# A change to a kernel

A Trainium2 kernel in raw Bass. Each change is traced through the code before it is run; then its result is given, and at the end why.

## The inputs

From the reference program:

~~~python
D_MODEL = 1024
BATCH = 1
SEQ = 512
DEPTH = 2
DEC_BATCH = 8
DEC_SEQ = 1
PAST_LEN = 1024
PAGE_SIZE = 128
N_EVEN = (DEPTH + 1) // 2
N_ODD = DEPTH // 2
POOL_WIDTH = D_MODEL // 2
POOL_GROUPS = 4
POOL_GROUP_DIM = POOL_WIDTH // POOL_GROUPS
POOL_WINDOWS = (2, 4, 8, 16)
POOL_STATE = max(POOL_WINDOWS) - 1
RET_HEADS = 4
RET_QK_DIM = 64
RET_V_DIM = (D_MODEL - POOL_WIDTH) // RET_HEADS
RET_CHUNK = 128
ROPE_BASE = 10000.0
RET_QK = RET_HEADS * RET_QK_DIM
RET_V = RET_HEADS * RET_V_DIM
AB_IN = POOL_WIDTH + 2 * RET_QK + 2 * RET_V
FOX_HEADS = 16
FOX_HEAD_DIM = D_MODEL // FOX_HEADS
FOX_BLOCK = 128
FOX_IN = 3 * D_MODEL + FOX_HEADS
N_MEM = 256
MEM_HEADS = 4
MEM_HEAD_DIM = D_MODEL // MEM_HEADS
N_GROUPS = 4
EXPERTS_PER_GROUP = 4
N_EXPERTS = N_GROUPS * EXPERTS_PER_GROUP
EXPERT_HIDDEN = D_MODEL // 4
TOP_K_FINE = 2
DEEPNORM_ALPHA = (2 * DEPTH) ** 0.25
DEEPNORM_BETA = (8 * DEPTH) ** -0.25
LN_EPS = 1e-5
kernel_name = 'hybrid_pool_retention_fox_hmoe_step'
~~~

The reference program's inputs, by name, type and shape:

~~~text
x_prompt: float32 [1, 512, 1024]
x_sample: float32 [8, 1, 1024]
mem_prompt: float32 [1, 256, 1024]
state_pool: float32 [1, 8, 15, 512]
state_ret: float32 [1, 8, 4, 64, 128]
cache_fox_k: float32 [1, 80, 128, 16, 64]
cache_fox_v: float32 [1, 80, 128, 16, 64]
cache_fox_logf: float32 [1, 80, 128, 16]
cache_mem_k: float32 [2, 8, 256, 4, 256]
cache_mem_v: float32 [2, 8, 256, 4, 256]
page_table: int32 [8, 8]
ln_g: float32 [2, 3, 1024]
ln_b: float32 [2, 3, 1024]
ab_w_in: float32 [1, 1024, 2048]
pool_w: float32 [1, 4, 128, 128]
pool_scale: float32 [1, 512]
ret_gn_g: float32 [1, 512]
ab_w_o: float32 [1, 1024, 1024]
fox_w_in: float32 [1, 1024, 3088]
fox_b_f: float32 [1, 16]
fox_w_o: float32 [1, 1024, 1024]
mem_wq: float32 [2, 1024, 1024]
mem_wkv: float32 [2, 1024, 2048]
mem_wo: float32 [2, 1024, 1024]
moe_w_gc: float32 [2, 1024, 4]
moe_b_gc: float32 [2, 4]
moe_w_gf: float32 [2, 4, 1024, 4]
moe_b_gf: float32 [2, 4, 4]
moe_w_up: float32 [2, 16, 1024, 256]
moe_w_gate: float32 [2, 16, 1024, 256]
moe_w_down: float32 [2, 16, 256, 1024]
~~~

## The kernel

This version passes the check below. Parts that the changes do not touch are left out, as marked.

~~~python
from contextlib import ExitStack
import numpy as np
import concourse.bass as bass
from concourse import mybir
P = 128
D = 1024
KT = D // P
SEQ = 512
NS = 8
T = SEQ + NS
HALF = T // 2
NCH = SEQ // P
NMEM = 256
NT = NCH + 1
ALPHA = float(4 ** 0.25)
EPS = 1e-5
BW = 256
RING = 4
PAGES = 8
# ... lines 20 to 26 stand in the diff
        return [(m, h) for m in range(tiles) for h in range(2)]
    if kind == "halved":
# ... lines 29 to 39 stand in the diff
        nb = 0
        for name, tiles, kind in PHASES:
            self.start[name], self.block0[name] = len(self.seq), nb
# ... lines 43 to 48 stand in the diff
        for name, m, h in self.seq:
            e = evac_engine(name, m, h)
            n[e] += 1
            self.count.append((e, n[e]))
    def groups(self, name):
        s = self.start[name]
        return [(g, m, h) for g, (nm, m, h) in enumerate(self.seq) if nm == name]
# ... lines 56 to 74 left out
        self.start, self.count = {}, []
        n = {"A": 0, "V": 0}
        for name, k, engines in TRANSPOSES:
# ... lines 78 to 84 left out
PROJ = Projections()
TR = Transposes()
MOE_PER_SLOT = NBLK // 2
def constants():
    c, at = [], {}
    def put(name, a):
        a = np.asarray(a, np.float32)
        full = np.zeros((P, a.shape[1]), np.float32)
        full[:a.shape[0]] = a
        at[name] = (sum(x.shape[1] for x in c), a.shape[1])
        c.append(full)
# ... lines 96 to 108 left out
    pos = np.concatenate([np.arange(SEQ), np.full(NS, 1024)]).astype(f)
# ... lines 110 to 120 left out
    win = np.zeros((120, 4 * NS))
# ... lines 122 to 148 left out
def build(nc, a, o):
# ... lines 150 to 157 left out
    with ctx:
# ... lines 159 to 161 left out
        def S(name):
            if name not in sems:
                sems[name] = ctx.enter_context(nc.semaphore(name))
            return sems[name]
        W = sb("W", [P, 8, 2048])
        X = sb("X", [P, KT, T])
        BIG = sb("BIG", [P, 2 * KT * T])
        O = sb("O", [P, KT, T])
        TMP = sb("TMP", [P, KT, T])
        TOK = sb("TOK", [P, NT * D])
        MKV = sb("MKV", [P, 4 * D])
        CS = sb("CS", [P, CONST.shape[1]])
        PRM = sb("PRM", [P, 104])
        EX = sb("EX", [P, 1040])
        SM = sb("SM", [P, 1104])
        BT = sb("BT", [P, 1808], bf16)
# ... lines 178 to 182 left out
        def bank(i, n=1):
            return PS[:, i * 512:(i + n) * 512]
        def cst(name, rows=P):
            s, n = CONST_AT[name]
            return CS[0:rows, s:s + n]
        def view(t, start, *dims):
            n = int(np.prod(dims))
            flat = t[:, start:start + n]
            if len(dims) == 1:
                return flat
            names = "abcd"[:len(dims)]
            return flat.rearrange(f"p ({' '.join(names)}) -> p {' '.join(names)}", **dict(zip(names[1:], dims[1:])))
        def bc(ap, axis, n):
            return ap.unsqueeze(axis).to_broadcast(list(ap.shape[:axis]) + [n] + list(ap.shape[axis:]))
        TMPF = TMP[:, :, :].rearrange("p a b -> p (a b)")
        OF = O[:, :, :].rearrange("p a b -> p (a b)")
        HT_ = view(BIG, 0, 16, T)
        ident = cst("ident")
        ident16 = CS[0:16, CONST_AT["ident"][0]:CONST_AT["ident"][0] + 16]
        ones = cst("ones")
        U = view(TMPF, 0, 4, 536)
        ROPE_T = view(TMPF, 2144, 2, HALF)
        QDEC = view(TMPF, 2664, 2, SEQ)
        W1 = view(MKV, 0, 4, 536)
        W2 = view(MKV, 2144, 3, 536)
        DIFF = view(BIG, 12 * T, 4, T)
        K_TOK = view(TOK, 0, NCH, 256)
        V_TOK = view(TOK, 1024, NCH, 512)
        SC = view(TOK, 3072, 2, 512)
        KVS = view(TOK, 4096, 768)
# ... lines 213 to 223 stand in the diff
        XGT = view(BIG, 2048, 2, KT, P)
        HID = view(BIG, 4096, 2, 256)
        HIDT = view(BIG, 4608, 2, 2, P)
        YB = view(BIG, 5120, 2, D)
        LNG, LNB = view(MKV, 0, D), view(MKV, D, D)
        XT = view(TOK, 0, NT, D)
# ... lines 230 to 240 left out
        IDENT_B, CAUSAL_B, SEL_B = BT[:, 0:P], BT[:, P:2 * P], BT[0:96, 2 * P:2 * P + 16]
        C3 = BT[0:96, 272:272 + SEQ]
# ... lines 243 to 267 left out
        Wl = [W[:, s, :].rearrange("p (k n) -> p k n", k=KT) for s in range(6)]
# ... lines 269 to 272 left out
        def wait_evac(eng, count):
            e, n = count
            eng.wait_ge(S("proj_A" if e == "A" else "proj_V"), n)
        def wait_out(eng, name, half=None, tiles=range(24)):
            av, vv = PROJ.out(name, half, tiles)
            if av:
                eng.wait_ge(S("proj_A"), av)
            if vv:
                eng.wait_ge(S("proj_V"), vv)
# ... lines 282 to 295 left out
        def arrived(n):
            s_ = PROJ.slot[n]
            c = sum(1 for k in range(n + 1) if PROJ.slot[k] == s_)
            return S(f"w_in{s_}"), 16 * (c + (MOE_PER_SLOT if n >= FIRST1 else 0))
# ... lines 300 to 303 left out
        def _(sp):
            sp.dma_start(X[:, :, :], a["x"]).then_inc(S("ld_x"), 16)
            def load(n):
                name = [p[0] for p in PHASES if PROJ.block0[p[0]] <= n][-1]
                prev = PROJ.before(n)
# ... lines 309 to 332 left out
            def memory_keys(l, s_):
                for j in range(4):
                    sp.dma_start(sample(j), a["mem_kt"][l, 4 * s_ + j]).then_inc(S(f"page{2 * j}"), 16)
            def memory_values(l, s_):
                for j in range(4):
                    dst = sample(j).rearrange("p (c n) -> p c n", c=2)
                    sp.dma_start(dst, a["cache_mem_v"][l, 4 * s_ + j].rearrange("(c p) n -> p c n", p=P)).then_inc(S(f"page{2 * j}"), 16)
            def expert(l, j, q, e):
                if j is not None:
                    sp.wait_ge(S("gu_acc"), j - 1 + NBLK * l)
                for half in range(2):
                    sp.dma_start(W[:, 3 * q + half, :], a["moe_w_gu"][l, half, bass.ds(e, 1)].rearrange("e p n -> p (e n)")).then_inc(S(f"w_in{3 * q + half}"), 16)
                if j is not None:
                    sp.wait_ge(S("dn_acc"), (j - 1) * 2 + 2 * NBLK * l)
                sp.dma_start(W[:, 3 * q + 2, :], a["moe_w_down"][l, bass.ds(e, 1)].rearrange("e p n -> p (e n)")).then_inc(S(f"w_in{3 * q + 2}"), 16)
            for l in range(2):
                if l == 0:
                    for n in range(2):
                        load(n)
# ... lines 352 to 357 stand in the diff
                else:
                    for n in range(FIRST1, FIRST1 + RING):
                        load(n)
                    sp.wait_ge(S("ld_prm"), 64)
                    sp.wait_ge(S("gu_acc"), NBLK)
                    sp.wait_ge(S("dn_acc"), 2 * NBLK)
# ... lines 364 to 388 left out
                sp.wait_ge(S("mqk"), 2 * l + 1)
                memory_keys(l, 1)
                sp.wait_ge(S("mqk"), 2 * l + 2)
                memory_values(l, 0)
                sp.wait_ge(S("mpv"), 2 * l + 1)
                memory_values(l, 1)
                sp.wait_ge(S("proj_acc"), PROJ.released(PROJ.block0[f"mo{l}"] + 3))
                sp.wait_ge(S("blocks_known"), l + 1)
                for q in range(2):
                    if q == 1:
                        sp.wait_ge(S("gx0"), 16 * (1 + NBLK // 2 * l))
                    e = sp.value_load(EB[0:1, q:q + 1], min_val=0, max_val=NE - 1)
                    expert(l, None, q, e)
                with sp.Fori(1, NBLK // 2) as i:
                    for q in range(2):
                        e = sp.value_load(EB[0:1, bass.ds(i * 2 + q, 1)], min_val=0, max_val=NE - 1)
                        expert(l, i * 2 + q, q, e)
        @block.tensor
# ... lines 407 to 428 stand in the diff
                    e, c = TR.count[n - 2]
                    pe.wait_ge(S("tr_" + e), c)
                for c0, src in parts:
                    k, m = src.shape[0], src.shape[1]
                    last = nc.tensor.transpose(bank(4 + n % 2)[0:m, c0:c0 + k], src, ident[0:k, 0:k])
                last.then_inc(S("tr_acc"), 1)
            def ln_mean(q, h):
                pe.wait_ge(S("ln_sum"), 2 * q + 1)
                mm(bank(6)[:, 0:HALF], cst("meanD"), XSUM).then_inc(S("ln_mean"), 1)
# ... lines 438 to 441 left out
            def ln_var(q, h):
# ... lines 443 to 445 left out
                mm(bank(7)[:, 0:HALF], cst("meanD"), XSUM).then_inc(S("ln_var"), 1)
            def ln_hooks(q, name, h, p0, p1):
                return {p0: lambda: ln_mean_after(q, name, h), p1: lambda: ln_var(q, h)}
# ... lines 449 to 457 left out
            def to_rows(name, src, tiles=range(NT)):
                for t in tiles:
# ... lines 460 to 493 stand in the diff
                cols = slice(c * P, (c + 1) * P)
                if c >= 1:
                    pe.wait_ge(S("ret_p"), 2 * c)
                for h in (0, 2, 1, 3):
                    r = slice(64 * (h % 2), 64 * (h % 2) + 64)
                    last = mm(bank(6 - h % 2)[:, (h // 2) * P:(h // 2 + 1) * P], HT_[r, 2 + h // 2, cols], HT_[r, h // 2, cols])
                last.then_inc(S("ret_sc"), 1)
                if c >= 1:
                    pe.wait_ge(S("ret_state"), 2 * c)
                for h in range(4):
# ... lines 504 to 509 stand in the diff
                for h in (0, 2, 1, 3):
                    r = slice(64 * (h % 2), 64 * (h % 2) + 64)
                    o_ = bank(7 - 4 * (h % 2))[:, (h // 2) * P:(h // 2 + 1) * P]
                    last = mm(o_, V_TOK[:, c, h * P:(h + 1) * P], SC[:, c % 2, h * P:(h + 1) * P], True, c == 0)
# ... lines 514 to 519 stand in the diff
            for b in range(NS):
                for h in range(4):
                    r = slice(64 * (h % 2), 64 * (h % 2) + 64)
# ... lines 523 to 534 stand in the diff
                    if u >= 2:
                        pe.wait_ge(S("hn_cent"), u - 1)
                    mm(bank(4 + u % 2)[:, 0:HALF], cst("meanH"), RO[:, u // 2, (u % 2) * HALF:(u % 2 + 1) * HALF]).then_inc(S("hn_mean"), 1)
                if u >= 1:
                    v = u - 1
                    pe.wait_ge(S("hn_sq"), v + 1)
# ... lines 541 to 551 stand in the diff
                    wait_tr(pe, "z")
                    def forget():
                        pe.wait_ge(S("ld_prm"), 64)
# ... lines 555 to 653 left out
                    hooks = {2: lambda: (flip_pages(0), flip_pages(1)), 4: lambda: (flip_pages(2), flip_pages(3)),
# ... lines 655 to 657 left out
                    for v in range(34):
# ... lines 659 to 664 left out
                        if v in hooks:
                            hooks[v]()
                    def ready_fox(m, h, pos):
                        if pos == 0:
                            pe.wait_ge(S("fa_out"), 8)
# ... lines 670 to 680 stand in the diff
                    if u >= 2:
                        pe.wait_ge(S("ma_p"), 16 * l + u - 1)
                    for j in range(2):
                        last = mm(bank(6 + u % 2)[:, 0:NMEM], HT_[:, 2 * h + j, qt * P:(qt + 1) * P], MK[:, 2 * h + j, :], j == 0, j == 1)
# ... lines 685 to 734 left out
                hooks = {1: lambda: sample_keys(0), 9: lambda: sample_keys(1), 13: flip_sample}
# ... lines 736 to 845 left out
        def _(dve):
            V = nc.vector
            steps = [0]
            def link(ins):
                steps[0] += 1
                ins.then_inc(S("dve_step"), 1)
                dve.wait_ge(S("dve_step"), steps[0])
            def evac(name, put, hooks={}):
# ... lines 854 to 860 stand in the diff
                x = X[:, m, h * HALF:(h + 1) * HALF]
                return V.scalar_tensor_tensor(x, x, ALPHA, src[:, 0:HALF], ALU.mult, ALU.add)
            def ln_cent(q, h, name):
                x = X[:, :, h * HALF:(h + 1) * HALF]
# ... lines 865 to 867 left out
                V.tensor_reduce(XSUM, x.rearrange("p k n -> p n k"), AX.X, ALU.add).then_inc(S("ln_sum"), 1)
                dve.wait_ge(S("ln_mean"), q + 1)
                V.tensor_tensor(x, x, bc(bank(6)[:, 0:HALF], 1, KT), ALU.subtract).then_inc(S("ln_cent"), 1)
            def ln_sum_squares(q, h):
                dve.wait_ge(S("ln_sq"), q + 1)
                V.tensor_reduce(XSUM, TMP[:, :, h * HALF:(h + 1) * HALF].rearrange("p k n -> p n k"), AX.X, ALU.add).then_inc(S("ln_sum"), 1)
# ... lines 874 to 879 left out
            def ln_hooks(q, name, h, p0, p1, p2):
                return {p0: lambda: ln_cent(q, h, name), p1: lambda: ln_sum_squares(q, h), p2: lambda: ln_norm(q, h)}
# ... lines 882 to 954 left out
            def spread_queries_m(l):
                wait_out(dve, f"mq{l}")
                V.tensor_copy(QM[:, :, 0:32:9], HT_[:, 0:8:2, SEQ:T].rearrange("p f b -> p b f"))
                V.tensor_copy(QM[:, :, 4:32:9], HT_[:, 1:8:2, SEQ:T].rearrange("p f b -> p b f")).then_inc(S("qm"), 1)
# ... lines 959 to 965 left out
            def pick_m(l, s_):
                dve.wait_ge(S("mpv"), 2 * l + s_ + 1)
                V.scalar_tensor_tensor(HEADS_M.rearrange("p (h d) -> p h d", h=4), bank(6, 2).rearrange("p (h d) -> p h d", h=4), RZ[:, s_:s_ + 1],
                                       bc(cst("pick4"), 2, D // 4), ALU.mult, ALU.mult).then_inc(S("s_heads"), 1)
# ... lines 970 to 972 left out
            V.memset(bank(0, 8), 0.0).then_inc(S("ps_zero"), 1)
            link(V.memset(QM, 0.0))
            V.memset(U[:, :, 0:16], 0.0).then_inc(S("u_pad"), 1)
# ... lines 976 to 1021 stand in the diff
                dve.wait_ge(S("ret_sc"), c + 1)
                for odd in range(2):
                    V.tensor_tensor(SC[:, c % 2, :].rearrange("p (a b i) -> p a b i", a=2, b=2)[:, :, odd, :],
                                    bank(6 - odd)[:, 0:256].rearrange("p (a i) -> p a i", a=2),
                                    cst("decay").rearrange("p (a b i) -> p a b i", a=2, b=2)[:, :, odd, :], ALU.mult).then_inc(S("ret_p"), 1)
# ... lines 1027 to 1037 left out
            dve.wait_ge(S("ld_pool"), 48)
            for bp in range(4):
                for q in range(2):
                    V.scalar_tensor_tensor(SR[:, q, 2 * bp:2 * bp + 2, :], SR[:, q, 2 * bp:2 * bp + 2, :], cst("gam1")[:, q:q + 1],
                                           bank(4 + bp).rearrange("p (b q e) -> p b q e", b=2, q=2)[:, :, q, :], ALU.mult, ALU.add).then_inc(S("rs_state"), 1)
            dve.wait_ge(S("rs_o_out"), 2)
            dve.wait_ge(S("ld_prm"), 64)
            for u in range(9):
                if u < 8:
                    x = RO[:, u // 2, (u % 2) * HALF:(u % 2 + 1) * HALF]
                    dve.wait_ge(S("hn_mean"), u + 1)
                    V.tensor_tensor(x, x, bank(4 + u % 2)[:, 0:HALF], ALU.subtract).then_inc(S("hn_cent"), 1)
                if u >= 1:
# ... lines 1051 to 1053 left out
                    link(V.reciprocal(HN[:, v % 2, 1, :], HN[:, v % 2, 1, :]))
                    dve.wait_ge(S("hn_cent"), v + 1)
# ... lines 1056 to 1062 stand in the diff
                qi = 4 * l
                if l == 1:
                    def put_fox(m, h, src):
                        dst = HT_[:, m, h * HALF:(h + 1) * HALF] if m < 16 else TMP[:, m - 16, h * HALF:(h + 1) * HALF]
# ... lines 1067 to 1074 left out
                    for v in range(34):
# ... lines 1076 to 1080 left out
                        if v >= 5 and (v - 5) % 4 == 0:
# ... lines 1082 to 1084 left out
                                dve.wait_ge(S("s_turn"), 5)
                            V.tensor_copy(O[:, i, 0:SEQ], bank(i % 2)).then_inc(S("fa_out"), 1)
# ... lines 1087 to 1094 stand in the diff
                        softmax("ma", u, 16 * l, bank(6 + u % 2), NMEM, 1.0 / 16.0)
                    if 1 <= u <= 16:
# ... lines 1097 to 1099 left out
                    if u >= 7 and (u - 7) % 4 == 0:
                        for dt in range(2):
                            t = 2 * ((u - 7) // 4) + dt
                            dve.wait_ge(S("ma_o"), 8 * l + t + 1)
                            V.tensor_copy(O[:, t, 0:SEQ], bank(dt)).then_inc(S("ma_out"), 1)
# ... lines 1105 to 1219 left out
                for n, t in enumerate(ORDER):
# ... lines 1221 to 1235 left out
                    else:
                        last = V.tensor_scalar(z, z, mv[:, 0:1], rs, ALU.subtract, ALU.mult)
                    last.then_inc(S("z_rows"), 1)
        @block.scalar
        def _(act):
            A = nc.scalar
            def copy(out, in_, scale=None):
# ... lines 1243 to 1255 stand in the diff
                put(bank(4 + g % 2)).then_inc(S("tr_A"), 1)
            def ln_square(q, h):
                act.wait_ge(S("ln_cent"), q + 1)
                A.activation(TMP[:, :, h * HALF:(h + 1) * HALF], X[:, :, h * HALF:(h + 1) * HALF], ACT.Square).then_inc(S("ln_sq"), 1)
            def ln_finish(q, h, between=None):
# ... lines 1261 to 1263 left out
                A.activation(SD, bank(7)[:, 0:HALF], ACT.Sqrt, bias=cst("eps")).then_inc(S("ln_sd"), 1)
# ... lines 1265 to 1268 left out
                for k in range(KT):
                    x = X[:, k, h * HALF:(h + 1) * HALF]
                    A.activation(x, x, ACT.Identity, scale=PRM[:, p0 + k:p0 + k + 1], bias=PRM[:, 48 + p0 + k:49 + p0 + k]).then_inc(S("ln_out"), 1)
            def ln_hooks(q, h, p0, p1):
                return {p0: lambda: ln_square(q, h), p1: lambda: ln_finish(q, h)}
            def store(dst, src, name="stored"):
                act.dma_start(dst, src).then_inc(S(name), 16)
                totals[name] = totals.get(name, 0) + 16
            totals = {}
            act.dma_start(PRM[:, :], a["prm"]).then_inc(S("ld_prm"), 16)
            act.dma_start(STATE_POOL, a["state_pool"][0].rearrange("b t c -> (b t) c")).then_inc(S("ld_pool"), 16)
            act.dma_start(W[:, 7, 0:512], a["pool_w"]).then_inc(S("ld_pool"), 16)
            act.dma_start(SR, a["state_ret"]).then_inc(S("ld_pool"), 16)
            act.dma_start(PT[0:1, :], a["page_table"].rearrange("(o b) c -> o (b c)", o=1)).then_inc(S("ld_prm"), 16)
            act.dma_start(SM[:, 180:308], a["fox_w_f"]).then_inc(S("ld_prm"), 16)
            act.dma_start(BF, a["fox_b_f"]).then_inc(S("ld_prm"), 16)
# ... lines 1285 to 1287 left out
            store(o["pool_past"], a["state_pool"][0, :, 1:15, :])
            def put_abin(m, h, src):
# ... lines 1290 to 1318 stand in the diff
                    act.wait_ge(S("hn_out"), u - 1)
# ... lines 1320 to 1331 stand in the diff
                    def forget():
                        act.wait_ge(S("ld_prm"), 64)
                        for h in range(2):
                            act.wait_ge(S("f_acc"), h + 1)
                            A.activation(FZ[:, h * HALF:(h + 1) * HALF], bank(6 + h)[0:16, 0:HALF], ACT.Identity, bias=BF).then_inc(S("fz"), 1)
                    def forget_exp():
                        act.wait_ge(S("f_abs"), 1)
                        A.activation(FA, FA, ACT.Exp, scale=-1.0).then_inc(S("f_ln"), 1)
                        act.wait_ge(S("f_ln"), 1)
                        A.activation(FA, FA, ACT.Ln, bias=cst("one")[0:16, :]).then_inc(S("f_ln"), 1)
                    def forget_rows():
                        act.wait_ge(S("logf_rows"), 1)
                        copy(LROW[:, 0:NCH, :], bank(6)[:, 0:64].rearrange("p (t h) -> p t h", t=NCH))
                        copy(LROW[0:NS, NCH, :], bank(6)[0:NS, 64:80]).then_inc(S("logf_out"), 1)
# ... lines 1346 to 1394 left out
                    for v in range(33):
# ... lines 1396 to 1402 left out
                                normal(2 * v + n)
                        if v in sample_steps:
# ... lines 1405 to 1418 stand in the diff
                    act.wait_ge(S("s_max"), 2 * l + 1)
                    for s_ in range(2):
                        A.activation(PM[:, s_, :], bank(2)[:, s_ * NMEM:(s_ + 1) * NMEM], ACT.Exp, scale=1.0 / 16.0, bias=SQ[:, 3, s_:s_ + 1],
                                     accum_out=SQ[:, 5, s_:s_ + 1]).then_inc(S("s_weights"), 1)
                def put_flipped_m():
                    act.wait_ge(S("s_turn"), 5 * l + 1)
                    copy(PTM, bank(3).rearrange("p (s c r) -> p s c r", s=2, c=2)).then_inc(S("s_turned"), 1)
# ... lines 1426 to 1642 left out
~~~

## The check

Each version is built for the chip and then run in the instruction-level simulator with its race detector on. The run must end, and the outputs must be finite and agree with the reference within bounds. A version can fail by a data race, a semaphore race, a deadlock, NaN or inf, wrong values, a read of memory that it has not written, or a refusal by the build. The simulator fills memory that was never written with NaN and refuses most reads of bytes that still belong to an earlier tile. The race detector takes semaphore waits and drains, with what follows from them, as order. Queue order serves between TensorE's matmuls and transposes, except in the row-tile case below; on another engine it does not order a compute instruction's write after an earlier compute instruction's read, whatever the distance. It also counts as data races, when nothing orders them, two engines on one PSUM bank and 32-partition quadrant, reads included; two matmuls from different row tiles of one tiling mode into one bank and quadrant; and two Pool instructions in which different Q7 cores both read or both write the same 16 partitions, the cores being counted from each operand's start partition. A wait on an engine's compute instruction covers its earlier compute instructions. Most reads of SBUF or PSUM bytes last written under another tensor's name are refused, padding included.

## Change 1, to the kernel above

~~~diff
--- before.py
+++ after.py
@@ -20,7 +20,7 @@
 NE = 16
 NBLK = 24
 MB = -1.0e30
-PHASES = [("ab_in", 16, "wide"), ("ab_o", 8, "halved"), ("kv0", 16, "mem"), ("mq0", 8, "halved"), ("mo0", 8, "halved"),
+PHASES = [("ab_in", 16, "wide"), ("kv0", 16, "mem"), ("ab_o", 8, "halved"), ("mq0", 8, "halved"), ("mo0", 8, "halved"),
           ("fox_in", 24, "wide"), ("fox_o", 8, "halved"), ("kv1", 16, "mem"), ("mq1", 8, "halved"), ("mo1", 8, "halved")]
 def groups_of(kind, tiles):
     if kind == "wide":
@@ -29,11 +29,14 @@
         return [(m, h) for h in range(2) for m in range(tiles)]
     return [(m, 0) for m in range(tiles)]
 def evac_engine(name, m, h):
-    if name == "ab_in" and m >= 12:
+    if name == "kv0" or name == "ab_in" and m >= 12:
         return "A"
     if name in ("ab_o", "mo0", "mo1", "fox_o"):
         return "V"
     return "A" if (m + h) % 2 == 0 else "V"
+def beside_retention(name, pos):
+    return name == "kv0" or name == "ab_in" and pos >= 24
+BESIDE = [("ab_in", pos) for pos in range(24, 32)] + [("kv0", pos) for pos in range(16)]
 class Projections:
     def __init__(self):
         self.start, self.block0, self.seq = {}, {}, []
@@ -43,6 +46,13 @@
             self.seq += [(name, m, h) for m, h in groups_of(kind, tiles)]
             nb += tiles // 2
         self.blocks = nb
+        self.bank, self.prev, last = [], [], {}
+        for g, (name, m, h) in enumerate(self.seq):
+            pos = g - self.start[name]
+            b = pos % 2 if beside_retention(name, pos) else pos % 4
+            self.bank.append(b)
+            self.prev.append(last.get(b))
+            last[b] = g
         self.slot = [n % RING for n in range(nb)]
         self.count = []
         n = {"A": 0, "V": 0}
@@ -213,11 +223,11 @@
         STATE_POOL = O[0:120, 4, 0:512]
         POOLW = view(W[:, 7, :], 0, 4, P)
         SR = view(W[:, 6, :], 0, 2, NS, P)
-        KDIAG = view(MKV, 0, NS, 256)
+        KDIAG = view(W[:, 5, :], 0, NS, 256)
         RO = O[:, 4:8, :]
         ST = view(EX, 0, 2, 2, P)
         HN = view(BIG, 12 * T, 2, 2, HALF)
-        MEMT = view(TOK, 0, KT, NMEM)
+        MEMT = [view(W[:, 4, :], 0, KT, NMEM), view(TOK, 0, KT, NMEM)]
         MK = view(MKV, 0, KT, NMEM)
         MV = view(MKV, 2048, 2, D)
         XG = view(BIG, 0, 2, D)
@@ -352,6 +362,7 @@
                     sp.dma_start(CS[:, :], a["const"]).then_inc(S("ld_const"), 16)
                     for n in range(2, PROJ.block0["mo0"]):
                         load(n)
+                    sp.wait_ge(S("proj_acc"), PROJ.start["ab_o"])
                     sp.wait_ge(S("st_early"), 16 * 3)
                     sp.wait_ge(S("rs_o"), 1)
                     sp.wait_ge(S("pool_acc"), 8)
@@ -407,22 +418,36 @@
         def _(pe):
             def mm(out, lhsT, rhs, start=True, stop=True, **kw):
                 return nc.tensor.matmul(out, lhsT, rhs, start=start, stop=stop, **kw)
-            def proj(name, src, ready, hooks={}, n=HALF):
-                for pos, (g, m, h) in enumerate(PROJ.groups(name)):
+            def group(name, pos, src, n=HALF):
+                g, m, h = PROJ.groups(name)[pos]
+                pe.wait_ge(*arrived(PROJ.block0[name] + m // 2))
+                if PROJ.prev[g] is not None:
+                    wait_evac(pe, PROJ.count[PROJ.prev[g]])
+                w = Wl[PROJ.slot[PROJ.block0[name] + m // 2]]
+                b = bank(PROJ.bank[g])
+                for k in range(KT):
+                    if name in ("kv0", "kv1") and m >= 8:
+                        last = mm(b[:, 0:BW], src[:, k, (m % 2) * P:(m % 2 + 1) * P], w[:, k, :], k == 0, k == KT - 1)
+                    else:
+                        last = mm(b[:, 0:n], w[:, k, (m % 2) * P:(m % 2 + 1) * P],
+                                  src[:, k, h * HALF:h * HALF + n], k == 0, k == KT - 1)
+                last.then_inc(S("proj_acc"), 1)
+            def proj(name, src, ready, hooks={}, n=HALF, until=None):
+                for pos, (g, m, h) in list(enumerate(PROJ.groups(name)))[:until]:
                     ready(m, h, pos)
-                    pe.wait_ge(*arrived(PROJ.block0[name] + m // 2))
-                    if g >= 4:
-                        wait_evac(pe, PROJ.count[g - 4])
-                    w = Wl[PROJ.slot[PROJ.block0[name] + m // 2]]
-                    for k in range(KT):
-                        if name in ("kv0", "kv1") and m >= 8:
-                            last = mm(bank(g % 4)[:, 0:BW], src[:, k, (m % 2) * P:(m % 2 + 1) * P], w[:, k, :], k == 0, k == KT - 1)
-                        else:
-                            last = mm(bank(g % 4)[:, 0:n], w[:, k, (m % 2) * P:(m % 2 + 1) * P],
-                                      src[:, k, h * HALF:h * HALF + n], k == 0, k == KT - 1)
-                    last.then_inc(S("proj_acc"), 1)
+                    group(name, pos, src, n)
                     if pos in hooks:
                         hooks[pos]()
+            done = [0]
+            def beside(n):
+                for name, pos in BESIDE[done[0]:done[0] + n]:
+                    if name == "ab_in":
+                        group(name, pos, X)
+                    else:
+                        if pos == 0:
+                            pe.wait_ge(S("ld_mem"), 16)
+                        group(name, pos, MEMT[0], NMEM)
+                done[0] += n
             def transposes(name, i, parts):
                 n = TR.start[name] + i
                 if n >= 2:
@@ -460,34 +485,50 @@
                     w = P if t < NCH else NS
                     for g in range(2):
                         transposes(name, 2 * t + g, [(c * P, src[:, 4 * g + c, t * P:t * P + w]) for c in range(4)])
-            def memory(l, hooks):
-                proj(f"kv{l}", MEMT, lambda m, h, pos: pe.wait_ge(S("ld_mem"), 16 * (l + 1)) if pos == 0 else None, hooks, NMEM)
-            pe.wait_ge(S("ps_zero"), 1)
-            proj("ab_in", X, lambda m, h, pos: pe.wait_ge(S("ld_x"), 16) if pos == 0 else None)
-            pe.wait_ge(S("ld_const"), 16)
-            wait_out(pe, "ab_in")
-            for r in range(8):
+            def windows():
+                pe.wait_ge(S("ld_pool"), 48)
+                for g in range(4):
+                    last = mm(bank(4)[:, g * NS:(g + 1) * NS], STATE_POOL[:, g * P:(g + 1) * P], cst("win", 120)[:, g * NS:(g + 1) * NS])
+                last.then_inc(S("win_acc"), 1)
+            def rotate(r):
+                if r == 0:
+                    pe.wait_ge(S("ld_const"), 16)
+                wait_out(pe, "ab_in", r % 2, [4 + r // 2])
                 if r >= 2:
                     pe.wait_ge(S("rope_used"), r - 1)
                 mm(bank(6 + r % 2)[:, 0:HALF], cst("rot"), HT_[:, r // 2, (r % 2) * HALF:(r % 2 + 1) * HALF]).then_inc(S("rope_acc"), 1)
-            pe.wait_ge(S("rope_out"), 8)
-            for c in range(NCH):
+            def mix_pool(g):
+                pe.wait_ge(S("pool_diff"), 1)
+                for u in (2 * g, 2 * g + 1):
+                    if u >= 2:
+                        pe.wait_ge(S("pool_out"), u - 1)
+                    mm(bank(4 + u % 2)[:, 0:HALF], POOLW[:, u // 2, :], DIFF[:, u // 2, (u % 2) * HALF:(u % 2 + 1) * HALF]).then_inc(S("pool_acc"), 1)
+            def key_rows(c):
+                if c == 0:
+                    pe.wait_ge(S("pool_out"), 8)
+                    pe.wait_ge(S("rope_out"), 8)
                 transposes("ab_k", c, [(f * P, HT_[:, 2 + f, c * P:(c + 1) * P]) for f in range(2)])
-            for c in range(NCH):
+            def value_rows(c):
                 transposes("ab_v", c, [(f * P, HT_[:, 4 + f, c * P:(c + 1) * P]) for f in range(4)])
+            def both(*steps):
+                for f in steps:
+                    f()
+            pe.wait_ge(S("ps_zero"), 1)
+            proj("ab_in", X, lambda m, h, pos: pe.wait_ge(S("ld_x"), 16) if pos == 0 else None,
+                 {7: windows, 10: lambda: rotate(0), 11: lambda: rotate(1), 12: lambda: rotate(2), 13: lambda: both(lambda: rotate(3), lambda: mix_pool(0)),
+                  14: lambda: both(lambda: rotate(4), lambda: mix_pool(1)), 15: lambda: both(lambda: rotate(5), lambda: mix_pool(2)),
+                  16: lambda: both(lambda: mix_pool(3)), 17: lambda: rotate(6), 18: lambda: rotate(7),
+                  20: lambda: key_rows(0), 21: lambda: key_rows(1), 22: lambda: key_rows(2), 23: lambda: key_rows(3)}, until=24)
+            beside(1)
+            wait_out(pe, "ab_in", None, range(12))
+            value_rows(0)
+            value_rows(1)
+            beside(1)
+            value_rows(2)
+            value_rows(3)
+            beside(1)
             transposes("ab_s", 0, [(f * P, HT_[:, 2 + f, SEQ:T]) for f in range(2)])
             transposes("ab_s", 1, [(f * P, HT_[:, 4 + f, SEQ:T]) for f in range(4)])
-            pe.wait_ge(S("ld_pool"), 48)
-            pe.wait_ge(S("rope_used"), 8)
-            for g in range(4):
-                last = mm(bank(6)[:, g * NS:(g + 1) * NS], STATE_POOL[:, g * P:(g + 1) * P], cst("win", 120)[:, g * NS:(g + 1) * NS])
-            last.then_inc(S("win_acc"), 1)
-            pe.wait_ge(S("pool_diff"), 1)
-            for u in range(8):
-                if u >= 2:
-                    pe.wait_ge(S("pool_out"), u - 1)
-                mm(bank(6 + u % 2)[:, 0:HALF], POOLW[:, u // 2, :], DIFF[:, u // 2, (u % 2) * HALF:(u % 2 + 1) * HALF]).then_inc(S("pool_acc"), 1)
-            pe.wait_ge(S("pool_out"), 8)
             wait_tr(pe, "ab_s")
             pe.wait_ge(S("ret_qdec"), 1)
             for c in range(NCH):
@@ -504,6 +545,7 @@
                     r = slice(64 * (h % 2), 64 * (h % 2) + 64)
                     last = mm(bank(4)[r, (h // 2) * P:(h // 2 + 1) * P], K_TOK[:, c, h * 64:(h + 1) * 64], V_TOK[:, c, h * P:(h + 1) * P])
                 last.then_inc(S("ret_kv"), 1)
+                beside(1)
                 pe.wait_ge(S("ret_p"), 2 * (c + 1))
                 if c >= 1:
                     pe.wait_ge(S("ret_o_out"), 2 * c)
@@ -514,6 +556,7 @@
                     if c >= 1:
                         last = mm(o_, ST[r, (c - 1) % 2, h // 2, :], QDEC[r, h // 2, cols], False, True)
                 last.then_inc(S("ret_o"), 1)
+            beside(2)
             pe.wait_ge(S("ret_state"), 8)
             pe.wait_ge(S("ret_o_out"), 2 * NCH)
             pe.wait_ge(S("kdiag"), 1)
@@ -523,12 +566,14 @@
                     last = mm(bank(4 + b // 2)[r, (2 * (b % 2) + h // 2) * P:(2 * (b % 2) + h // 2 + 1) * P],
                               KDIAG[0:NS, b, h * 64:(h + 1) * 64], KVS[0:NS, 256 + h * P:256 + (h + 1) * P])
             last.then_inc(S("rs_kv"), 1)
+            beside(2)
             pe.wait_ge(S("rs_state"), 8)
             for h in (0, 2, 1, 3):
                 for b in range(NS):
                     r = slice(64 * (h % 2), 64 * (h % 2) + 64)
                     last = mm(bank(3 - h % 2)[:, (h // 2) * NS + b:(h // 2) * NS + b + 1], SR[r, h // 2, b, :], HT_[r, h // 2, SEQ + b:SEQ + b + 1])
             last.then_inc(S("rs_o"), 1)
+            beside(2)
             pe.wait_ge(S("rs_o_out"), 2)
             for u in range(9):
                 if u < 8:
@@ -541,11 +586,13 @@
                     if v >= 2:
                         pe.wait_ge(S("hn_sd"), v - 1)
                     mm(bank(6 + v % 2)[:, 0:HALF], cst("meanH"), HN[:, v % 2, 0, :]).then_inc(S("hn_var"), 1)
+                beside(1)
+            beside(2)
             def ready_abo(m, h, pos):
                 if pos == 0:
                     pe.wait_ge(S("hn_out"), 8)
                     pe.wait_ge(S("hn_sd"), 8)
-            proj("ab_o", O, ready_abo, ln_hooks(0, "ab_o", 0, 9, 13))
+            proj("ab_o", O, ready_abo, ln_hooks(0, "ab_o", 0, 9, 12))
             for l in range(2):
                 if l == 1:
                     from_rows("z")
@@ -670,11 +717,11 @@
                             pe.wait_ge(S("fa_p"), 64)
                             pe.wait_ge(S("sa_out"), 4)
                     proj("fox_o", O, ready_fox, ln_hooks(4, "fox_o", 0, 9, 13))
-                memory(l, ln_hooks(4 * l + 1, "fox_o" if l else "ab_o", 1, 1, 5))
+                    proj("kv1", MEMT[1], lambda m, h, pos: pe.wait_ge(S("ld_mem"), 32) if pos == 0 else None, ln_hooks(5, "fox_o", 1, 1, 5), NMEM)
                 qi = 4 * l
                 def ready_mq(m, h, pos):
                     pe.wait_ge(S("ln_out"), 8 * (qi + 1 + h))
-                proj(f"mq{l}", X, ready_mq)
+                proj(f"mq{l}", X, ready_mq, ln_hooks(1, "ab_o", 1, 1, 5) if l == 0 else {})
                 wait_out(pe, f"mq{l}")
                 def scores(u):
                     h, qt = u // 4, u % 4
@@ -854,7 +901,7 @@
                 for pos, (g, m, h) in enumerate(PROJ.groups(name)):
                     if evac_engine(name, m, h) == "V":
                         dve.wait_ge(S("proj_acc"), g + 1)
-                        put(m, h, bank(g % 4)).then_inc(S("proj_V"), 1)
+                        put(m, h, bank(PROJ.bank[g])).then_inc(S("proj_V"), 1)
                     if pos in hooks:
                         hooks[pos]()
             def residual(m, h, src):
@@ -976,46 +1023,53 @@
             def put_abin(m, h, src):
                 dst = U[:, m, 16 + h * HALF:16 + (h + 1) * HALF] if m < 4 else HT_[:, m - 4, h * HALF:(h + 1) * HALF]
                 return V.tensor_copy(dst, src[:, 0:HALF])
-            evac("ab_in", put_abin)
-            dve.wait_ge(S("ld_const"), 16)
-            V.tensor_copy(IDENT_B, ident)
-            V.tensor_copy(CAUSAL_B, cst("causal"))
-            V.tensor_copy(SEL_B, cst("stack3", 96))
-            V.memset(C3, 0.0)
-            for r in range(8):
+            e_ = 16 + SEQ
+            sums = [W1[:, 0], W2[:, 0], W1[:, 2], W2[:, 2]]
+            def tables():
+                dve.wait_ge(S("ld_const"), 16)
+                V.tensor_copy(IDENT_B, ident)
+                V.tensor_copy(CAUSAL_B, cst("causal"))
+                V.tensor_copy(SEL_B, cst("stack3", 96))
+                V.memset(C3, 0.0)
+            def window_sums():
+                wait_out(dve, "ab_in", None, range(4))
+                dve.wait_ge(S("u_pad"), 1)
+                link(V.tensor_tensor(W1[:, :, 1:e_], U[:, :, 1:e_], U[:, :, 0:e_ - 1], ALU.add))
+                link(V.tensor_tensor(W2[:, :, 3:e_], W1[:, 1:4, 3:e_], W1[:, 1:4, 1:e_ - 2], ALU.add))
+                link(V.tensor_tensor(W1[:, 2:4, 7:e_], W2[:, 1:3, 7:e_], W2[:, 1:3, 3:e_ - 4], ALU.add))
+                link(V.tensor_tensor(W2[:, 2, 15:e_], W1[:, 3, 15:e_], W1[:, 3, 7:e_ - 8], ALU.add))
+            def differences():
+                dve.wait_ge(S("win_acc"), 1)
+                for g in range(4):
+                    w = 2 ** (g + 1)
+                    V.scalar_tensor_tensor(DIFF[:, g, 16:SEQ], sums[g][:, 32:e_], 1.0 / w, U[:, g, 32:e_], ALU.mult, ALU.subtract)
+                    link(V.tensor_tensor(DIFF[:, g, 0:16], sums[g][:, 16:32], cst("rcount")[:, 16 * g:16 * g + 16], ALU.mult))
+                    V.tensor_tensor(DIFF[:, g, 0:16], DIFF[:, g, 0:16], U[:, g, 16:32], ALU.subtract)
+                    link(V.tensor_tensor(DIFF[:, g, SEQ:T], bank(4)[:, g * NS:(g + 1) * NS], U[:, g, e_:16 + T], ALU.add))
+                    last = V.scalar_tensor_tensor(DIFF[:, g, SEQ:T], DIFF[:, g, SEQ:T], 1.0 / w, U[:, g, e_:16 + T], ALU.mult, ALU.subtract)
+                last.then_inc(S("pool_diff"), 1)
+            def rotate(r):
                 hc = slice((r % 2) * HALF, (r % 2 + 1) * HALF)
                 x = HT_[:, r // 2, hc]
                 dve.wait_ge(S("rope_acc"), r + 1)
-                wait_out(dve, "ab_in")
+                wait_out(dve, "ab_in", r % 2, [4 + r // 2])
                 V.tensor_tensor(ROPE_T[:, r % 2, :], bank(6 + r % 2)[:, 0:HALF], cst("sin")[:, hc], ALU.mult).then_inc(S("rope_used"), 1)
                 link(V.tensor_tensor(x, x, cst("cos")[:, hc], ALU.mult))
                 dve.wait_ge(S("rope_used"), r + 1)
                 V.tensor_tensor(x, x, ROPE_T[:, r % 2, :], ALU.add).then_inc(S("rope_out"), 1)
-            for c in range(NCH):
+            def key_rows(c):
                 g = TR.start["ab_k"] + c
                 dve.wait_ge(S("tr_acc"), g + 1)
                 V.tensor_tensor(K_TOK[:, c, :], bank(4 + g % 2)[:, 0:256], cst("kdec"), ALU.mult).then_inc(S("tr_V"), 1)
-            dve.wait_ge(S("rope_out"), 8)
-            for q in range(2):
-                last = V.tensor_tensor(QDEC[:, q, :].rearrange("p (c i) -> p c i", c=NCH), HT_[:, q, 0:SEQ].rearrange("p (c i) -> p c i", c=NCH),
-                                       bc(cst("qdec")[:, q * P:(q + 1) * P], 1, NCH), ALU.mult)
-            last.then_inc(S("ret_qdec"), 1)
-            dve.wait_ge(S("u_pad"), 1)
-            e_ = 16 + SEQ
-            link(V.tensor_tensor(W1[:, :, 1:e_], U[:, :, 1:e_], U[:, :, 0:e_ - 1], ALU.add))
-            link(V.tensor_tensor(W2[:, :, 3:e_], W1[:, 1:4, 3:e_], W1[:, 1:4, 1:e_ - 2], ALU.add))
-            link(V.tensor_tensor(W1[:, 2:4, 7:e_], W2[:, 1:3, 7:e_], W2[:, 1:3, 3:e_ - 4], ALU.add))
-            link(V.tensor_tensor(W2[:, 2, 15:e_], W1[:, 3, 15:e_], W1[:, 3, 7:e_ - 8], ALU.add))
-            dve.wait_ge(S("win_acc"), 1)
-            sums = [W1[:, 0], W2[:, 0], W1[:, 2], W2[:, 2]]
-            for g in range(4):
-                w = 2 ** (g + 1)
-                V.scalar_tensor_tensor(DIFF[:, g, 16:SEQ], sums[g][:, 32:e_], 1.0 / w, U[:, g, 32:e_], ALU.mult, ALU.subtract)
-                link(V.tensor_tensor(DIFF[:, g, 0:16], sums[g][:, 16:32], cst("rcount")[:, 16 * g:16 * g + 16], ALU.mult))
-                V.tensor_tensor(DIFF[:, g, 0:16], DIFF[:, g, 0:16], U[:, g, 16:32], ALU.subtract)
-                link(V.tensor_tensor(DIFF[:, g, SEQ:T], bank(6)[:, g * NS:(g + 1) * NS], U[:, g, e_:16 + T], ALU.add))
-                last = V.scalar_tensor_tensor(DIFF[:, g, SEQ:T], DIFF[:, g, SEQ:T], 1.0 / w, U[:, g, e_:16 + T], ALU.mult, ALU.subtract)
-            last.then_inc(S("pool_diff"), 1)
+            def decayed_queries():
+                dve.wait_ge(S("rope_out"), 8)
+                for q in range(2):
+                    last = V.tensor_tensor(QDEC[:, q, :].rearrange("p (c i) -> p c i", c=NCH), HT_[:, q, 0:SEQ].rearrange("p (c i) -> p c i", c=NCH),
+                                           bc(cst("qdec")[:, q * P:(q + 1) * P], 1, NCH), ALU.mult)
+                last.then_inc(S("ret_qdec"), 1)
+            evac("ab_in", put_abin, {5: tables, 8: window_sums, 9: differences, 11: lambda: rotate(0), 12: lambda: rotate(1), 13: lambda: rotate(2),
+                                     14: lambda: rotate(3), 15: lambda: rotate(4), 16: lambda: rotate(5), 18: lambda: rotate(6), 19: lambda: rotate(7),
+                                     20: decayed_queries, 21: lambda: key_rows(0), 22: lambda: key_rows(1), 23: lambda: key_rows(2), 24: lambda: key_rows(3)})
             wait_tr(dve, "ab_s")
             V.tensor_tensor(KDIAG[0:NS], bc(KVS[0:NS, 0:256], 1, NS), bc(ident[0:NS, 0:NS], 2, 256), ALU.mult).then_inc(S("kdiag"), 1)
             for c in range(NCH):
@@ -1056,7 +1110,7 @@
                     link(V.tensor_tensor(x, x, HN[:, v % 2, 1, :], ALU.mult))
                     V.scalar_tensor_tensor(x, x, PRM[:, 100 + v // 2:101 + v // 2], HT_[:, 8 + v // 2, (v % 2) * HALF:(v % 2 + 1) * HALF],
                                            ALU.mult, ALU.mult).then_inc(S("hn_out"), 1)
-            evac("ab_o", residual, ln_hooks(0, "ab_o", 0, 8, 11, 13))
+            evac("ab_o", residual, ln_hooks(0, "ab_o", 0, 8, 10, 12))
             def put_kv(m, h, src):
                 return V.tensor_copy(MK[:, m, :] if m < 8 else MV[:, m % 2, (m // 2 - 4) * BW:(m // 2 - 3) * BW], src[:, 0:NMEM])
             for l in range(2):
@@ -1087,8 +1141,9 @@
                         if v in sample_steps:
                             sample_steps[v]()
                     evac("fox_o", residual, ln_hooks(4, "fox_o", 0, 8, 11, 13))
-                evac(f"kv{l}", put_kv, ln_hooks(4 * l + 1, "fox_o" if l else "ab_o", 1, 0, 3, 5))
-                evac(f"mq{l}", lambda m, h, src: V.tensor_copy(HT_[:, m, h * HALF:(h + 1) * HALF], src[:, 0:HALF]))
+                    evac("kv1", put_kv, ln_hooks(5, "fox_o", 1, 0, 3, 5))
+                evac(f"mq{l}", lambda m, h, src: V.tensor_copy(HT_[:, m, h * HALF:(h + 1) * HALF], src[:, 0:HALF]),
+                     ln_hooks(1, "ab_o", 1, 0, 3, 5) if l == 0 else {})
                 spread_queries_m(l)
                 for u in range(20):
                     if u < 16:
@@ -1243,13 +1298,23 @@
                 if scale is None:
                     return A.activation(out, in_, ACT.Copy)
                 return A.activation(out, in_, ACT.Copy, scale=scale)
-            def evac(name, put, hooks={}):
-                for pos, (g, m, h) in enumerate(PROJ.groups(name)):
-                    if evac_engine(name, m, h) == "A":
-                        act.wait_ge(S("proj_acc"), g + 1)
-                        put(m, h, bank(g % 4)).then_inc(S("proj_A"), 1)
+            def put_out(name, pos, put):
+                g, m, h = PROJ.groups(name)[pos]
+                if evac_engine(name, m, h) == "A":
+                    act.wait_ge(S("proj_acc"), g + 1)
+                    put(m, h, bank(PROJ.bank[g])).then_inc(S("proj_A"), 1)
+            def evac(name, put, hooks={}, until=None):
+                for pos in range(len(PROJ.groups(name)))[:until]:
+                    put_out(name, pos, put)
                     if pos in hooks:
                         hooks[pos]()
+            def put_kv(m, h, src):
+                return copy(MK[:, m, :] if m < 8 else MV[:, m % 2, (m // 2 - 4) * BW:(m // 2 - 3) * BW], src[:, 0:NMEM])
+            done = [0]
+            def beside(n):
+                for name, pos in BESIDE[done[0]:done[0] + n]:
+                    put_out(name, pos, put_abin if name == "ab_in" else put_kv)
+                done[0] += n
             def tr(name, i, put):
                 g = TR.start[name] + i
                 act.wait_ge(S("tr_acc"), g + 1)
@@ -1290,29 +1355,45 @@
                 if m >= 12:
                     return A.activation(HT_[:, m - 4, h * HALF:(h + 1) * HALF], src[:, 0:HALF], ACT.Silu)
                 return copy(U[:, m, 16 + h * HALF:16 + (h + 1) * HALF] if m < 4 else HT_[:, m - 4, h * HALF:(h + 1) * HALF], src[:, 0:HALF])
-            evac("ab_in", put_abin)
-            for c in range(NCH):
+            def load_memory():
+                act.dma_start(MEMT[0], a["mem"]).then_inc(S("ld_mem"), 16)
+            def store_pool():
+                wait_out(act, "ab_in", None, range(4))
+                store(o["pool_new"], U[:, :, 16 + SEQ - 15:16 + T], "st_early")
+            def mix_pool(g):
+                act.wait_ge(S("ld_prm"), 64)
+                for u in (2 * g, 2 * g + 1):
+                    act.wait_ge(S("pool_acc"), u + 1)
+                    A.activation(O[:, u // 2, (u % 2) * HALF:(u % 2 + 1) * HALF], bank(4 + u % 2)[:, 0:HALF], ACT.Copy,
+                                 scale=PRM[:, 96 + u // 2:97 + u // 2]).then_inc(S("pool_out"), 1)
+            def value_rows(c):
                 tr("ab_v", c, lambda src: copy(V_TOK[:, c, :], src))
+            evac("ab_in", put_abin, {5: load_memory, 9: store_pool, 13: lambda: mix_pool(0), 14: lambda: mix_pool(1), 15: lambda: mix_pool(2),
+                                     16: lambda: mix_pool(3)}, until=24)
+            beside(1)
+            value_rows(0)
+            value_rows(1)
+            beside(1)
+            value_rows(2)
+            value_rows(3)
+            beside(1)
             tr("ab_s", 0, lambda src: copy(KVS[0:NS, 0:256], src[0:NS, 0:256], 0.125))
             tr("ab_s", 1, lambda src: copy(KVS[0:NS, 256:768], src[0:NS, :]))
-            wait_out(act, "ab_in")
-            store(o["pool_new"], U[:, :, 16 + SEQ - 15:16 + T], "st_early")
-            act.wait_ge(S("ld_prm"), 64)
-            for u in range(8):
-                act.wait_ge(S("pool_acc"), u + 1)
-                A.activation(O[:, u // 2, (u % 2) * HALF:(u % 2 + 1) * HALF], bank(6 + u % 2)[:, 0:HALF], ACT.Copy,
-                             scale=PRM[:, 96 + u // 2:97 + u // 2]).then_inc(S("pool_out"), 1)
             for c in range(NCH):
+                beside(1)
                 act.wait_ge(S("ret_o"), c + 1)
                 for odd in range(2):
                     copy(RO[:, odd::2, c * P:(c + 1) * P], bank(7 - 4 * odd)[:, 0:256].rearrange("p (h i) -> p h i", h=2)).then_inc(S("ret_o_out"), 1)
+            beside(2)
             act.wait_ge(S("ret_state"), 8)
             store(o["ret_prompt"], ST[:, (NCH - 1) % 2, :, :], "st_early")
+            beside(2)
             act.wait_ge(S("rs_state"), 8)
             store(o["ret_sample"], SR, "st_early")
             act.wait_ge(S("rs_o"), 1)
             for odd in range(2):
                 copy(RO[:, odd::2, SEQ:T], bank(3 - odd)[:, 0:2 * NS].rearrange("p (h b) -> p h b", h=2)).then_inc(S("rs_o_out"), 1)
+            beside(2)
             for u in range(8):
                 act.wait_ge(S("hn_cent"), u + 1)
                 if u >= 2:
@@ -1320,12 +1401,12 @@
                 if u == 0:
                     act.wait_ge(S("pool_acc"), 8)
                 A.activation(HN[:, u % 2, 0, :], RO[:, u // 2, (u % 2) * HALF:(u % 2 + 1) * HALF], ACT.Square).then_inc(S("hn_sq"), 1)
+                beside(1)
                 act.wait_ge(S("hn_var"), u + 1)
                 A.activation(HN[:, u % 2, 1, :], bank(6 + u % 2)[:, 0:HALF], ACT.Sqrt, bias=cst("eps")).then_inc(S("hn_sd"), 1)
+            beside(3)
             act.wait_ge(S("st_early"), totals["st_early"])
-            act.wait_ge(S("hn_out"), 8)
-            act.dma_start(MEMT, a["mem"]).then_inc(S("ld_mem"), 16)
-            evac("ab_o", None, ln_hooks(0, 0, 9, 13))
+            evac("ab_o", None, ln_hooks(0, 0, 9, 12))
             for l in range(2):
                 qi = 4 * l
                 if l == 1:
@@ -1405,14 +1486,14 @@
                             sample_steps[v]()
                     act.wait_ge(S("fa_o"), 8)
                     act.wait_ge(S("st_fv"), 16)
-                    act.dma_start(MEMT, a["mem"]).then_inc(S("ld_mem"), 16)
+                    act.dma_start(MEMT[1], a["mem"]).then_inc(S("ld_mem"), 16)
                     evac("fox_o", None, ln_hooks(4, 0, 9, 13))
-                evac(f"kv{l}", lambda m, h, src: copy(MK[:, m, :] if m < 8 else MV[:, m % 2, (m // 2 - 4) * BW:(m // 2 - 3) * BW], src[:, 0:NMEM]),
-                     ln_hooks(4 * l + 1, 1, 1, 5))
+                    evac("kv1", put_kv, ln_hooks(5, 1, 1, 5))
                 wait_out(act, f"kv{l}")
                 store(o["mem_k"][l], MK)
                 store(o["mem_v"][l].rearrange("(c p) n -> p c n", p=P), MV)
-                evac(f"mq{l}", lambda m, h, src: copy(HT_[:, m, h * HALF:(h + 1) * HALF], src[:, 0:HALF]))
+                evac(f"mq{l}", lambda m, h, src: copy(HT_[:, m, h * HALF:(h + 1) * HALF], src[:, 0:HALF]),
+                     ln_hooks(1, 1, 1, 5) if l == 0 else {})
                 if l == 1:
                     act.wait_ge(S("st_fk"), 16)
                 def sample_exp():
~~~

### Trace

**Step 1. Hunks in order.**
- PHASES: kv0 moves ahead of ab_o. `evac_engine` gives kv0 to "A". `BESIDE` lists 8 ab_in positions and 16 kv0 positions.
- Projections: per-group `bank` and `prev` replace `g % 4` and `g - 4`.
- Views: KDIAG moves from MKV to W slot 5. MEMT becomes W slot 4 for layer 0, TOK for layer 1.
- SP: a new wait on `proj_acc` before later loads.
- PE helpers: `group`, `proj(until)`, `beside`.
- PE prologue: windows (bank 4 instead of 6), rotate (banks 6, 7), pool mixing (banks 4, 5 instead of 6, 7) and key rows become hooks inside ab_in. The single `ld_const` wait moves into `rotate(0)`.
- PE retention: `beside` calls are inserted; ab_o hooks change; kv0 leaves the layer loop; the LN for half 1 attaches to mq0.
- DVE: the tables, window sums, differences, rotation, key rows and QDEC become hooks.
- ACT: `put_out`, `beside`, and hooks for the memory load, pool store and pool mixing.

**Step 2. Do the `beside` counts agree?** PE: 1+1+1, four in the chunk loop, 2, 2, 2, nine in `range(9)`, 2, which is 24. ACT: 3, four, 2, 2, 2, eight, 3, which is 24. `BESIDE` has 8+16 = 24. Both engines walk it in sequence order. All of its entries are on A: ab_in 24..31 has m = 12..15, and kv0 is entirely A. The `proj_A` counts therefore match issue order.

**Step 3. Banks.** ab_in 24 takes bank 0, prev 20; 25 takes bank 1, prev 21; 26 takes bank 0, prev 24. kv0 0 takes bank 0, prev ab_in 30. Retention uses 3 to 7, and rs_o uses 2 and 3. Are banks 2 and 3 free of ab_in 22 and 23 by then? `wait_out(pe, "ab_in", None, range(12))` precedes `value_rows(0)`, so yes. ab_o position 2 reuses bank 2 after `pe.wait_ge(S("rs_o_out"), 2)`. No conflict appears.

**Step 4. Can the hooks deadlock?** `rotate(r)` needs the evacuation of position 8+r. PE runs r = 0 after position 10 and r = 7 after 18, so the groups needed (8 and 15) are already issued. DVE `rotate(0)` follows position 11 and needs `rope_acc` 1, issued after PE position 10. PE `rotate(6)`, after 17, needs `rope_used` 5, which DVE gives in `rotate(4)` at its position 15. PE `mix_pool(0)` after 13 needs `pool_diff`, which DVE gives after 9 and which needs `win_acc` from PE position 7. PE `mix_pool(1)` needs `pool_out` 1 and 2, which ACT gives after its 13. `key_rows(0)` after 20 needs `rope_out` 8, given at DVE hook 19. `key_rows(2)` needs DVE `key_rows(0)` at hook 21. No cycle is found.

**Step 5. Moved constants: who orders CS before each reader?** CS is written by SP's `sp.dma_start(CS[:, :], a["const"]).then_inc(S("ld_const"), 16)`, issued after `load(0)` and `load(1)`.

In the old PE stream `pe.wait_ge(S("ld_const"), 16)` stood ahead of all constant readers. Now it is inside `rotate` under `if r == 0`, and that runs in hook 10. But the hook table begins `{7: windows, 10: lambda: rotate(0), ...`, and `windows` does
`pe.wait_ge(S("ld_pool"), 48)` and then `mm(bank(4)[...], STATE_POOL[...], cst("win", 120)[...])`.
It reads CS columns three positions before PE waits on `ld_const`.

Is there an indirect order? Each candidate at position 7:
- `ld_pool` 48 comes from three ACT DMAs (STATE_POOL, W slot 7, SR). None of them is CS.
- `ld_x` belongs to X alone.
- `arrived`: position 7 is m = 3, block 1. That load is issued before CS. Its completion therefore does not prove CS completion.
- `wait_evac`: position 7 waits for the previous user of bank 3, group 3 (m = 1, h = 1, ACT). Earlier groups waited on 0, 1 and 2. DVE first waits on `ld_const` in `tables`, hook 5, after its evacuations of positions 1 and 2; it evacuates 5 before that hook too. PE has waited on none of DVE's work after `tables`.
- `ps_zero` comes from DVE's first memset.

ACT's printed start waits on no `ld_const` before evacuating group 3. Lines 1285 to 1287 are left out and sit among DMA starts and a store; no printed line there gives the order.

So the DMA write of CS and the PE read of `cst("win")` are unordered.

**Step 6. Do other new readers of CS escape this?** DVE `tables` waits on `ld_const` at hook 5, so `differences` with `cst("rcount")` at hook 9 and the rotations are ordered. PE `rotate(0)` waits itself, and later PE uses (`rot`, `ident`, `meanH`) follow it. Only `windows` is exposed. DVE's wait cannot help it, for PE has waited on none of DVE's work after `tables`.

**Step 7. Bank 4 turnover.** DVE reads the windows result from bank 4 in `differences`. PE `mix_pool(0)` writes bank 4 only after `pool_diff`, whose increment is on DVE's last instruction and covers the earlier reads. `key_rows(0)` waits for `pool_out` 8 before reusing banks 4 and 5. These close.

**Step 8. MKV and W.** kv0 evacuation writes MK and MV over W1 and W2. ACT reaches it after `pool_acc` 8, which needed `pool_diff`, so the sums are spent. KDIAG in W slot 5 and MEMT[0] in slot 4 lie outside the ring of four. SP's later loads wait for `proj_acc` at `PROJ.start["ab_o"]`, covering all kv0 reads, and for `rs_o`, covering KDIAG. The expert loads come later still.

**Step 9. Gates and LN.** DVE reads `HT_[:, 8 + v // 2, ...]` in the head norm without a full ab_in wait. `rs_o_out` 2 comes from ACT after 3+4+2+2 = 11 `beside` groups, more than the 8 ab_in ones, so those writes are covered. In mq0, half 1 starts at position 8 and needs the LN run at hooks 1 and 5 on PE; that order holds.

**Step 10. Weighing.** The bank plan, counts, hooks and buffer moves hold. The `windows` read of CS does not: it has no happens-before edge from the constant load. If CS has not landed the operand is unwritten NaN; if it has, the access is still unordered. The race detector judges by waits, so a race on CS is expected whatever the timing. An unseen ACT wait in lines 1285 to 1287 is the only thing that could close it. The forecast is a data race, with a NaN or unwritten read as the lesser alternative.

Verdict before the run: it fails with a data race (chance of passing: 8 in 100).

### Result

The version failed with a data race.

~~~text
RaceCondition: Single-core race (core 0)
READ(CS) without proper synchronization with prior op WRITE(CS) that updates ld_const to 16, but this READ only waited on ld_const >= 0. The prior op is SDMA packets on HWDGE queue of SP (qSPDynamicHW) engines 0,1,2,3,4,5,6,7,8,9,10,11,12,13,14,15 (#3 on engine 0).
Prior Instruction I-55 :  SP DMACopy out=[dt.float32@CS_set:[[3244, 128], [1, 3244]]] in=[dt.float32@tables_set:[[3244, 128], [1, 3244]]] queue=qSPDynamicHW mode=Copy oob_is_err=True cce_op=AluOpType.bypass single_packet=False ant_dge_precooked=True  update:S[ld_const]+=16
Current Instruction I-2376 :  PE Matmult wait:S[ld_pool]>=48 out=[dt.float32@PS_set+2048:[[4096, 128], [1, 8]]] in=[dt.float32@CS_set+2964:[[3244, 120], [1, 8]], dt.float32@O_set+2080:[[4160, 120], [1, 128]]] start_tensor_calc=True stop_tensor_calc=True tile_size=(128, 128) tile_position=(0, 0) 
~~~

## Trying a fix

Step 5 found this fault. The current matmult I-2376 is the one in `windows`: it waits on `ld_pool` 48 and reads CS+2964, `cst("win")`, while PE has seen `ld_const` only at 0. The prior DMA I-55 raises `ld_const` to 16. PE needs that wait before this first reader.

~~~diff
--- before.py
+++ after.py
@@ -487,4 +487,5 @@
                         transposes(name, 2 * t + g, [(c * P, src[:, 4 * g + c, t * P:t * P + w]) for c in range(4)])
             def windows():
+                pe.wait_ge(S("ld_const"), 16)
                 pe.wait_ge(S("ld_pool"), 48)
                 for g in range(4):
~~~

The wait precedes the first PE read of CS, and every later PE reader follows it. SP issues the constant load right after blocks 0 and 1 and needs nothing that PE does after position 7, so no cycle arises. The wait in `rotate(0)` stays and is harmless. The remaining risk is a second fault behind the first, in the interleaved `beside` groups, the moved buffers or the layer norm beside mq0; the printed counts and banks close. Chance of passing: 80 in 100.

The patched version passed the check.

The pass confirms that the missing wait was the only fault the check reports in this version; the patched version was not run on a chip. The patch cures the fault with a real edge from the constant load to `windows`. TensorE takes its stream in order, so ab_in positions 8 to 10, which read no constants, now also stand behind this wait. The wait left in `rotate(0)` is redundant, and no other printed place needs mending.

## Why change 1 failed

The deciding rule is a skill page's, in the Trainium skill's page "DMA: Bandwidth & Descriptors": once a DMA's full increment has arrived, its data has landed; an intermediate value does not show it, and here nothing that PE had waited for by `windows` showed that the load of CS had landed. Before the change, `pe.wait_ge(S("ld_const"), 16)` stood right after ab_in, ahead of both the rotation and the window matmuls. By that rule a chip could also multiply by stale constants; not run on one.

The trace in hindsight. Step 5 decided it: it tested each indirect order and rejected it. The recounts hold: 24 `beside` groups on each engine, 11 before `rs_o_out`, and group 3 on ScalarE at m = 1, h = 1.

Steps 5 and 10 left one doubt, a possible ScalarE wait among left-out lines 1285 to 1287. The phrase "only waited on ld_const >= 0" settles that none reaches TensorE. The deadlock, bank and buffer closings of steps 3, 4 and 7 to 9 are in line with the patched version's pass. Step 8 on the later slot loads rests partly on the left-out lines 364 to 388.

To carry over. When work is hoisted into earlier hooks on an engine, list every DMA-loaded operand it reads, and check that a wait on that load's own semaphore still comes before the earliest reader in the new order, either on that engine or on another engine whose later work the reader waits for.
